# A change to a kernel

A Trainium2 kernel in raw Bass. Each change is traced through the code before it is run; then its result is given, and at the end why.

## The inputs

From the reference program:

~~~python
D_MODEL = 2048
BATCH = 1
SEQ = 256
DEPTH = 1
D_MIX = D_MODEL
D_LRU = D_MIX // 2
D_RWKV = D_MIX - D_LRU
LRU_HEADS = 8
LRU_HEAD_DIM = D_LRU // LRU_HEADS
CONV_WIDTH = 4
LRU_C = 8.0
RWKV_HEAD_DIM = 64
RWKV_HEADS = D_RWKV // RWKV_HEAD_DIM
DECAY_LORA = 64
AAA_LORA = 64
GATE_LORA = 160
RWKV_COLS = 3 * D_RWKV + DECAY_LORA + AAA_LORA + GATE_LORA
IN_COLS = 2 * D_LRU + RWKV_COLS
PEER_HEADS = 8
PEER_NKEYS = 128
PEER_EXPERTS = PEER_NKEYS * PEER_NKEYS
PEER_DQ = 256
PEER_DHALF = PEER_DQ // 2
PEER_TOPK = 16
PEER_BLOCK = 128
NORM_EPS = 1e-6
GN_EPS = 64e-5
kernel_name = "hybrid_rglru_rwkv7_peer"
~~~

The reference program's inputs, by name, type and shape:

~~~text
x: float32 [1, 256, 2048]
norm1_g: float32 [1, 2048]
w_in: float32 [1, 2048, 5408]
conv_w: float32 [1, 4, 1024]
conv_b: float32 [1, 1024]
lru_wa: float32 [1, 8, 128, 128]
lru_ba: float32 [1, 1024]
lru_wi: float32 [1, 8, 128, 128]
lru_bi: float32 [1, 1024]
lru_lambda: float32 [1, 1024]
rwkv_mu: float32 [1, 3360]
rwkv_w0: float32 [1, 1024]
rwkv_w2: float32 [1, 64, 1024]
rwkv_a0: float32 [1, 1024]
rwkv_a2: float32 [1, 64, 1024]
rwkv_g2: float32 [1, 160, 1024]
rwkv_k_k: float32 [1, 1024]
rwkv_k_a: float32 [1, 1024]
rwkv_r_k: float32 [1, 16, 64]
rwkv_lnx_w: float32 [1, 1024]
rwkv_lnx_b: float32 [1, 1024]
w_out: float32 [1, 2048, 2048]
norm2_g: float32 [1, 2048]
peer_wq: float32 [1, 2048, 2048]
peer_keys: float32 [1, 8, 2, 128, 128]
peer_u: float32 [1, 16384, 2048]
peer_v: float32 [1, 16384, 2048]
normf_g: float32 [2048]
~~~

## The kernel

This version passes the check below. Parts that the changes do not touch are left out, as marked.

~~~python
from contextlib import ExitStack
import numpy as np
import concourse.bass as bass
from concourse import mybir
F32 = mybir.dt.float32
F32R = mybir.dt.float32r
U32 = mybir.dt.uint32
BF16 = mybir.dt.bfloat16
ALU = mybir.AluOpType
ACT = mybir.ActivationFunctionType
AX_X = mybir.AxisListType.X
P = 128
SEQ = 256
NT2 = SEQ // P
D = 2048
KC = D // P
PIECE = 1024
D_LRU = 1024
CT = D_LRU // P
LORA_TILES = 3
GROUPS = 4
# ... lines 22 to 25 left out
NR = 5
# ... lines 27 to 38 left out
def w_in_order():
# ... lines 40 to 43 left out
    for g in range(1, GROUPS):
        order += group(g) + lru[3 * (g - 1):3 * g]
    return order + lru[9:]
ORDER = w_in_order()
N_IN = len(ORDER)
N_OUT = KC
N_Q = KC
# ... lines 51 to 53 left out
T_OUT = N_IN
T_Q = T_OUT + N_OUT
T_U = T_Q + N_Q
T_V = T_U + N_U
# ... lines 58 to 71 left out
N_BC = SEQ // BC_TOK
N_GATHER = 6
V_RAWS, V_HIS = 4, 3
V_FIRST = 44
# ... lines 76 to 81 stand in the diff
RWKV_JOBS = ["zw", "za", "gate", "ss", "kb", "bsum", "vt", "bt", "kt",
             "m1_0", "m1_1", "m3_0", "m3_1", "m2_0", "m2_1"]
for _lv in range(1, 6):
    RWKV_JOBS += [f"y{_lv}_0", f"y{_lv}_1"]
    for _half in range(2):
        RWKV_JOBS += [f"{_kind}{_lv}_{_half}" for _kind in (("t", "tt") if _lv < 5 else ("tt",))]
RWKV_JOBS += ["r0", "yc0", "st0", "sa0", "r1", "st1", "sa1", "r2", "yc1", "st2", "sa2", "r3", "sa3"]
RWKV_JOBS += ["yt"]
def psum_plan():
# ... lines 91 to 94 left out
    for g in range(GROUPS):
# ... lines 96 to 105 left out
    for c in range(CT):
# ... lines 107 to 109 left out
    for t in range(N_Q):
        names.append(("tile", T_Q + t, (T_Q + t) % 2))
# ... lines 112 to 118 left out
    for name, i, bank in names:
# ... lines 120 to 125 left out
    for (name, i), (bank, _) in PLAN.items():
# ... lines 127 to 131 left out
def hybrid_layer_kernel(nc, a, out):
    ctx = ExitStack()
    with ctx:
        sems = {}
        def sem(name):
            if name not in sems:
                sems[name] = ctx.enter_context(nc.semaphore(name))
            return sems[name]
# ... lines 140 to 149 left out
        lo = [at(f"lo{i}", [P, PIECE], F32R, raw_at + 4 * PIECE * i) for i in range(NR)]
        hi = [place(f"hi{i}", [P, PIECE], F32R) for i in range(NR)]
        hT_at = base[0]
        hT = place("hT", [P, 2, KC, SEQ], F32R)
        hT_hi, hT_lo = hT[:, 0], hT[:, 1]
# ... lines 155 to 161 left out
        xpad = at("xpad", [P, SEQ + 3], F32, idx_at + 1024)
        diag = [at(f"diag{i}", [P, P], F32, idx_at + o) for i, o in enumerate((448, 2080))]
        mshift_at = base[0]
        mshift = [place(f"mshift{i}", [P, 1 + SEQ]) for i in range(2)]
# ... lines 166 to 170 left out
        def ar(name, first, shape, dt=F32):
            assert first + int(np.prod(shape[1:])) * (2 if dt == BF16 else 4) // 4 <= ARENA_F, name
            return at(name, shape, dt, ARENA + 4 * first)
# ... lines 174 to 188 left out
        wai = nx("wai", [P, 2, CT, P])
        xc = nx("xc", [P, CT, SEQ])
        gate = nx("gate", [P, CT, SEQ])
        yR_hi = nx("yR_hi", [P, CT, SEQ], F32R)
# ... lines 193 to 198 stand in the diff
        inv_at = f[0]
        iP = nx("iP", [P, 2, SEQ])
        kk = nx("kk", [P, 2, SEQ])
        k2 = nx("k2", [P, 2, SEQ])
# ... lines 203 to 240 left out
        TK = TOPK_TILE * SEQ
        qT = [ar(f"qT{i}", TK + i * SEQ, [P, SEQ]) for i in range(2)]
# ... lines 243 to 315 left out
        raw_in = [sem(f"raw_in{i}") for i in range(NR)]
        hi_done, lo_done, mm_done = sem("hi_done"), sem("lo_done"), sem("mm_done")
        block = ctx.enter_context(nc.Block())
        def col(name, i=0, n=1):
            first = COLS[name][0] + i
            return cols[:, first:first + n]
# ... lines 322 to 327 left out
        omu, oka, psp = idxT[:, 0, 0:27], idxT[:, 0, 32:40], idxT[:, 0, 40:48]
        sp = [idxT[:, 0, 48 + 8 * i:56 + 8 * i] for i in range(7)]
        def bank(name, i):
            return ps[:, PLAN[name, i][0]]
        def freed(name, i):
            return free[PLAN[name, i][0]]
        def wait_full(eng, name, i):
            b, n = PLAN[name, i]
            if name == "tile":
                eng.wait_ge(mm_done, 2 * i + 2)
            else:
                eng.wait_ge(full[b], FULLS[name, i])
        def wait_free(eng, name, i):
            b, n = PLAN[name, i]
            if n:
                eng.wait_ge(free[b], n)
        def wait_read(eng, name, i):
            b, n = PLAN[name, i]
            eng.wait_ge(free[b], n + 1)
        def wait_raw(eng, n, it=0, step=2 * NR):
            eng.wait_ge(raw_in[n % NR], it * (16 * step // NR) + 16 * (n // NR + 1))
        def wait_slot(eng, n, it=0, step=2 * NR):
            eng.wait_ge(mm_done, it * step + (n - NR + 1))
        def dest(t):
            kind, c = ORDER[t]
            if kind == "lora":
                return lora[:, c]
            return rkv[(c // 2) % 2][:, "rkv".index(kind), c % 2]
        @block.sync
        def _(sync):
# ... lines 358 to 360 left out
            def load(n, src):
                if n >= NR:
                    sync.wait_ge(mm_done, n - NR + 1)
                sync.dma_start(raw[n % NR][:, :], src).then_inc(raw_in[n % NR], 16)
# ... lines 365 to 377 left out
            def load_v(k):
                i, half = k // 2, k % 2
                cols_v = slice(PIECE * half, PIECE * half + N_V_COLS[half])
                sync.wait_ge(mm_done, 2 * T_V + max(k - 2 * V_RAWS + 1, 0))
# ... lines 382 to 401 left out
            sync.wait_ge(mm_done, 2 * T_V - 4)
            for g in range(N_FIRST):
                load_one_i(g)
            sync.wait_ge(mm_done, 2 * T_V)
# ... lines 406 to 424 left out
        def _(pool):
# ... lines 426 to 444 left out
            pool.wait_ge(sem("yR_lo"), GROUPS)
# ... lines 446 to 463 left out
            def cast_rows(c):
                if c < N_CAST:
                    pool.wait_ge(mm_done, 2 * T_V - 4 + c // 2)
# ... lines 467 to 520 left out
        def _(act):
            def mark(ins, name, value):
                ins.then_inc(sem(name), 1)
                act.wait_ge(sem(name), value)
            def hi_piece(n, it=0, step=2 * NR):
# ... lines 526 to 528 left out
                nc.scalar.activation(hi[n % NR][:, :], raw[n % NR][:, :], ACT.Copy).then_inc(hi_done, 1)
            def norm_root(i):
                act.wait_ge(sem("ssq_done"), i + 1)
                nc.scalar.activation(sd, ssq, ACT.Sqrt, scale=1.0 / D, bias=eps_c).then_inc(
# ... lines 533 to 540 left out
            def turned_hi(job, gain):
                for j in range(8):
                    wait_full(act, job, j)
                    for c in range(2):
                        ins = nc.scalar.activation(hT_hi[:, 2 * j + c], bank(job, j)[
                            :, c * SEQ:(c + 1) * SEQ], ACT.Copy, scale=col(gain, 2 * j + c))
# ... lines 547 to 554 left out
            nc.scalar.activation(sp[1], sp[0], ACT.Exp, scale=-1.0).then_inc(sem("lam_exp"), 1)
            act.wait_ge(sem("lam_u"), 1)
            nc.scalar.activation(sp[3], sp[2], ACT.Ln).then_inc(sem("lam_ln"), 1)
            hi_piece(0)
            hi_piece(1)
            act.wait_ge(sem("cols_in"), 16)
# ... lines 561 to 581 stand in the diff
                if t:
                    result(t - 1)
# ... lines 584 to 590 stand in the diff
                        sem("lora_act"), 1)
            for g in range(GROUPS):
                marks = list(MARKS[g])
                def m(step):
                    if step in ROOM[g]:
                        tile(marks.pop(0))
# ... lines 597 to 599 left out
                for c in range(2):
                    ins = nc.scalar.activation(
                        w65[:, 4 * c:4 * c + 4, 1:65],
                        bank("zw", g)[:, c * SEQ:(c + 1) * SEQ].rearrange("p (k t) -> p k t", t=CHUNK),
                        ACT.Tanh, scale=0.5, bias=hw0[:, 2 * g + c:2 * g + c + 1])
                ins.then_inc(freed("zw", g), 1)
                wait_full(act, "za", g)
                for c in range(2):
                    ins = nc.scalar.activation(aT[:, c], bank("za", g)[:, c * SEQ:(c + 1) * SEQ],
                                               ACT.Tanh, scale=0.5, bias=ha0[:, 2 * g + c:2 * g + c + 1])
                ins.then_inc(freed("za", g), 1)
                wait_full(act, "gate", g)
                nc.scalar.activation(gT[:, :, :].rearrange("p c t -> p (c t)"), bank("gate", g),
                                     ACT.Copy).then_inc(freed("gate", g), 1)
                act.wait_ge(sem("scan_done"), g + 1)
                nc.scalar.activation(iP[:, :, :].rearrange("p c (k t) -> p (c k) t", t=CHUNK),
                                     P65[:, :, 1:65], ACT.Exp, scale=0.5 * EXPM).then_inc(
                    sem("ip_done"), 1)
                act.wait_ge(sem("ip_done"), g + 1)
                nc.scalar.activation(P65[:, :, :], P65[:, :, :], ACT.Exp, scale=-0.5 * EXPM).then_inc(
# ... lines 620 to 626 left out
                for name, dst in (("vt", Vt), ("bt", Bt), ("kt", Kt)):
                    wait_full(act, name, g)
                    nc.scalar.activation(dst[:, :, :, :].rearrange("p c k t -> p (c k t)"),
                                         bank(name, g), ACT.Copy).then_inc(freed(name, g), 1)
                m(4)
                for lv in range(1, 6):
                    for half in range(2):
                        for name, dst in (("t", Tm), ("tt", TT)):
# ... lines 635 to 638 left out
                            nc.scalar.activation(
                                dst[:, 4 * half:4 * half + 4].rearrange("p a b -> p (a b)"),
                                bank(job, g)[:, 0:4 * CHUNK], ACT.Copy).then_inc(freed(job, g), 1)
                for c in range(4):
                    rows = slice(64 * (c % 2), 64 * (c % 2) + 64)
                    wait_full(act, f"r{c}", g)
                    nc.scalar.activation(Rm[rows, :, :].rearrange("p a b -> p (a b)"),
                                         bank(f"r{c}", g)[rows, 0:256], ACT.Copy).then_inc(
# ... lines 647 to 655 left out
                nc.scalar.activation(yR_hi[:, 2 * g:2 * g + 2, :], yT[:, :, :], ACT.Copy).then_inc(
# ... lines 657 to 662 left out
            act.wait_ge(sem("yR_lo"), GROUPS)
            for c in range(CT):
# ... lines 665 to 667 left out
                nc.scalar.activation(li[:, c], bank("lru", c)[:, SEQ:2 * SEQ], ACT.Tanh, scale=0.5,
                                     bias=hbi[:, c:c + 1]).then_inc(freed("lru", c), 1)
            hi_out(4, 4)
            for c in range(CT):
                wait_read(act, "lru", c)
                ins = nc.scalar.activation(la[:, c], lr[:, c], ACT.Exp, scale=nsp[:, c:c + 1],
# ... lines 674 to 676 left out
            for c in range(CT):
                ins = nc.scalar.activation(lt[:, c], lr[:, c], ACT.Tanh, scale=psp[:, c:c + 1],
# ... lines 679 to 685 left out
            nc.scalar.activation(yL_hi[:, :, :], lt[:, :, :], ACT.Copy).then_inc(sem("yL_hi"), 1)
# ... lines 687 to 691 left out
            def scores_out(t):
                wait_full(act, "sub", t)
                nc.scalar.activation(sub[:, :, t, :], bank("sub", t)[:, 0:2 * P].rearrange(
                    "p (a b) -> p a b", a=2), ACT.Copy).then_inc(freed("sub", t), 1)
            for t in range(N_Q):
                hi_piece(2 * (T_Q + t) + 2)
                hi_piece(2 * (T_Q + t) + 3)
                if t >= 2:
# ... lines 700 to 706 stand in the diff
            def scores_in(i):
                wait_full(act, "tile", T_U + i)
                nc.scalar.activation(Zq[:, i // 4, :, i % 4], bank("tile", T_U + i)[:, 0:SEQ],
                                     ACT.Copy).then_inc(sem("z_in"), 1)
            for i in range(N_U):
                if i < N_U - 1:
                    hi_piece(2 * (T_U + i) + 2)
                    hi_piece(2 * (T_U + i) + 3)
# ... lines 715 to 728 left out
                if i == U_FIRST:
                    for q in range(3):
                        wait_full(act, "idx", q)
                        nc.scalar.activation(idxT[:, q], bank("idx", q)[:, 0:SEQ], ACT.Copy).then_inc(
                            freed("idx", q), 1)
            scores_in(N_U - 1)
            def v_hi(k):
# ... lines 736 to 738 left out
                act.wait_ge(mm_done, 2 * T_V + max(k - 2 * V_HIS + 1, 0))
                nc.scalar.activation(vhi[i % V_HIS][:, cols_v], vraw[i % V_RAWS][:, cols_v],
                                     ACT.Copy).then_inc(hi_done, 1)
            def one_hot_jt(g):
                wait_jcast(act, g)
                if g < 2:
                    act.wait_ge(mm_done, 2 * T_V - 3)
# ... lines 746 to 752 left out
            def gates_in(g):
                act.wait_ge(sem("gates_made"), g + 1)
                nc.scalar.activation(
                    Zq[:, :, TOK4 * g:TOK4 * g + TOK4, :].rearrange(
                        "p q t k -> p q (t k)").rearrange("p q (k t) -> p q k t", k=4),
                    gate_bank(g).rearrange("p (t q k) -> p q k t", t=TOK4, k=4), ACT.Copy).then_inc(
                    sem("gates_placed"), 1)
            def weights_turned(t):
                act.wait_ge(sem("wT_out"), t + 1)
                nc.scalar.activation(wT[:, t], sum_bank(t)[:, 0:P], ACT.Copy).then_inc(
                    sem("wT_in"), 1)
            act.wait_ge(sem("p_made"), 1)
            for s in range(N_TOK4 + S_LAG + 1):
                if s % 2 == 0 and s + 1 < N_TOK4:
                    one_hot_jt(s + 1)
                if s % 4 == 1 and 5 <= s <= N_TOK4 + 1:
                    b = (s - 5) // 4
                    act.wait_ge(sem("picks_summed"), 4 * b + 4)
                    nc.scalar.activation(wgt[:, 16 * b:16 * b + 16], wgt[:, 16 * b:16 * b + 16],
                                         ACT.Gelu_apprx_tanh).then_inc(sem("gelu_done"), 1)
# ... lines 773 to 778 left out
            def act_hi(q, part=slice(0, 4)):
                if q >= 2:
                    act.wait_ge(mm_done, 2 * T_V + 8 * (q - 1))
                nc.scalar.activation(
                    a_hi[q % 2][:, part, :].rearrange("p k (g t) -> p k g t", t=TOK4),
                    Zq[:, q].rearrange("p t k -> p (t k)").rearrange(
                        "p (g k t) -> p k g t", k=4, t=TOK4)[:, part], ACT.Copy).then_inc(
# ... lines 786 to 802 left out
        def _(dve):
# ... lines 804 to 809 left out
            def mark(ins, name, value):
                ins.then_inc(sem(name), 1)
                dve.wait_ge(sem(name), value)
            def out_of(ins, name, i):
                ins.then_inc(freed(name, i), 1)
                wait_read(dve, name, i)
            def lo_piece(n, it=0, step=2 * NR):
                dve.wait_ge(hi_done, it * step + (n + 1))
                V.tensor_tensor(lo[n % NR][:, :], raw[n % NR][:, :], hi[n % NR][:, :].bitcast(F32),
                                ALU.subtract).then_inc(lo_done, 1)
# ... lines 820 to 822 left out
            def stt(o, i0, s, i1, op0, op1):
                return V.scalar_tensor_tensor(out=o, in0=i0, scalar=s, in1=i1, op0=op0, op1=op1)
# ... lines 825 to 830 left out
            def sum_squares(i):
                dve.wait_ge(sem("squares_done"), 8 * i)
                V.tensor_reduce(ssq, ssq8.rearrange("p (t j) -> p t j", t=NT2), AX_X,
                                ALU.add).then_inc(sem("ssq_done"), 1)
            def turned_lo(job, gain):
                for j in range(8):
# ... lines 837 to 841 left out
                    ins.then_inc(freed(job, j), 1)
# ... lines 843 to 863 left out
            mark(ts(sp[2], sp[1], 1.0, None, ALU.add), "lam_u", 1)
            link(ts(sp[4], sp[2], -1.0, None, ALU.add))
# ... lines 866 to 869 left out
            link(V.tensor_tensor(sp[4], sp[4], sp[3], ALU.add))
            link(stt(sp[4], sp[5], 0.0, sp[4], ALU.max, ALU.add))
# ... lines 872 to 878 left out
            mark(ins, "identb_done", 1)
# ... lines 880 to 882 left out
            def result(t):
                kind, c = ORDER[t]
                if kind == "xb":
                    wait_read(dve, "tile", t)
                    link(ts(xc[:, c], xpad[:, 3:3 + SEQ], col("conv_w", 3 * CT + c), col("conv_b", c),
                            ALU.mult, ALU.add))
                    link(stt(xc[:, c], xpad[:, 2:2 + SEQ], col("conv_w", 2 * CT + c), xc[:, c],
                             ALU.mult, ALU.add))
                    link(stt(xc[:, c], xpad[:, 1:1 + SEQ], col("conv_w", CT + c), xc[:, c],
                             ALU.mult, ALU.add))
                    mark(stt(xc[:, c], xpad[:, 0:SEQ], col("conv_w", c), xc[:, c],
# ... lines 894 to 903 stand in the diff
                    result(t - 1)
            for t in range(9):
                tile(t)
                if t == 4:
                    dve.wait_ge(sem("lora_act"), 2)
                    mark(ts(lora[:, 1:3], lora[:, 1:3], 0.5, 0.5, ALU.mult, ALU.add), "lora_done", 1)
# ... lines 910 to 919 left out
            for g in range(GROUPS):
                marks = list(MARKS[g])
                def m(step):
                    if step in ROOM[g]:
                        tile(marks.pop(0))
                def cg(name, c):
                    return col(name, 2 * g + c)
                R, K, Vv = (rkv[g % 2][:, i] for i in range(3))
                m(0)
                mark(V.memset(w65[:, :, 0:1], 0.0), "w65_ready", g + 1)
                for c in range(2):
                    link(ts(kk[:, c], K[:, c], cg("k_k", c), None, ALU.mult))
                mark(V.tensor_tensor(sq[:, :, :], kk[:, :, :], kk[:, :, :], ALU.mult), "sq_done", g + 1)
                wait_read(dve, "zw", g)
                link(ts(w65[:, :, 1:65], w65[:, :, 1:65], 1.0, None, ALU.add))
# ... lines 935 to 941 left out
                mark(V.tensor_copy(sq[:, :, :].rearrange("p c (k i) -> p (c k) i", i=64),
                                   kn[:, :].unsqueeze(2).broadcast_to([P, 8, 64])), "kn_done", g + 1)
                wait_read(dve, "za", g)
                link(ts(aT[:, :, :], aT[:, :, :], 0.5, 0.5, ALU.mult, ALU.add))
                for c in range(2):
                    link(ts(k2[:, c], aT[:, c], cg("k_a", c), oka[:, 2 * g + c:2 * g + c + 1],
                            ALU.mult, ALU.add))
# ... lines 949 to 951 left out
                for c in range(2):
                    ins = stt(rk[:, c], R[:, c], cg("r_k", c), k2[:, c], ALU.mult, ALU.mult)
                mark(ins, "rk_done", g + 1)
                m(2)
                wait_full(dve, "kb", g)
                out_of(V.tensor_tensor(kk[:, :, :].rearrange("p c t -> p (c t)"),
# ... lines 958 to 960 left out
                mark(V.tensor_tensor(bt[:, :, :], bb[:, :, :], iP[:, :, :], ALU.mult), "bk_done", g + 1)
                dve.wait_ge(sem("p_done"), g + 1)
                link(stt(ARt[:, 0].rearrange("p c (k t) -> p (c k) t", t=CHUNK),
                         kk[:, :, :].rearrange("p c (k t) -> p (c k) t", t=CHUNK), -1.0,
                         P65[:, :, 0:64], ALU.mult, ALU.mult))
                mark(V.tensor_tensor(ARt[:, 1].rearrange("p c (k t) -> p (c k) t", t=CHUNK),
                                     R.rearrange("p c (k t) -> p (c k) t", t=CHUNK),
                                     P65[:, :, 1:65], ALU.mult), "ar_done", g + 1)
                m(3)
# ... lines 970 to 975 stand in the diff
                    return V.tensor_tensor(
                        dst, bank(job, g).rearrange("p (n w q) -> p n w q", n=4, w=2),
                        mU.unsqueeze(1).broadcast_to([P, 4, 2, CHUNK]), ALU.mult)
                for par in range(2):
# ... lines 980 to 983 left out
                    out_of(masked(f"m1_{par}", L1[:, mine]), f"m1_{par}", g)
                    wait_full(dve, f"m3_{par}", g)
                    out_of(V.tensor_tensor(
                        Tm[:, mine, :], bank(f"m3_{par}", g)[:, 0:4 * CHUNK].rearrange(
                            "p (n q) -> p n q", n=4), mask_b(m0, 4), ALU.mult), f"m3_{par}", g)
                    V.tensor_tensor(Tm[:, mine, :], Tm[:, mine, :], mask_b(idc[:, :], 4), ALU.add)
                    mark(V.tensor_tensor(TT[:, mine, :], TT[:, mine, :], mask_b(idc[:, :], 4), ALU.add),
                         "first_inverse", 2 * g + par + 1)
# ... lines 992 to 998 stand in the diff
                        wait_full(dve, job, g)
                        out_of(V.tensor_tensor(Ym[:, 4 * half:4 * half + 4],
                                               bank(job, g)[:, 0:4 * CHUNK].rearrange(
                                                   "p (a q) -> p a q", a=4),
                                               mask_b(masks[:, 3 + lv], 4), ALU.mult), job, g)
                    if lv < 3:
                        lo_piece(2 * mid + 1 + lv)
                    if lv == 3:
                        result(mid - 1)
                for c in range(4):
# ... lines 1009 to 1015 left out
                    out_of(V.tensor_copy(SA[rows, c // 2].rearrange("p a b -> p (a b)"),
                                         bank(f"sa{c}", g)[rows, 0:256]), f"sa{c}", g)
                    if c < 3:
                        wait_full(dve, f"st{c}", g)
                        out_of(V.tensor_tensor(ST[(c + 1) % 2][:, :, :],
# ... lines 1021 to 1023 left out
                    if c % 2:
# ... lines 1025 to 1028 left out
                        link(V.tensor_reduce(gsum[:, t], yp, AX_X, ALU.add))
                        out_of(stt(yd, gsum[:, t].unsqueeze(2).broadcast_to([P, 4, 64]), -1.0 / 64, yp,
                                   ALU.mult, ALU.add), f"yc{t}", g)
                        link(V.tensor_tensor(ysq[:, :, :], yd, yd, ALU.mult))
                        mark(V.tensor_reduce(gvar[:, t], ysq[:, :, :], AX_X, ALU.add),
                             "gvar_done", 2 * g + t + 1)
                    m(6 + c)
                    if c == 2:
# ... lines 1037 to 1042 stand in the diff
                             cg("lnb", c), ALU.mult, ALU.add)
                out_of(ins, "yt", g)
                link(V.tensor_tensor(yT[:, :, :], yT[:, :, :], bon[:, :, :], ALU.add))
                mark(V.tensor_tensor(yT[:, :, :], yT[:, :, :], gT[:, :, :], ALU.mult), "y_f32", g + 1)
                dve.wait_ge(sem("yR_hi"), g + 1)
                mark(V.tensor_tensor(yR_lo[:, 2 * g:2 * g + 2, :], yT[:, :, :],
                                     yR_hi[:, 2 * g:2 * g + 2, :].bitcast(F32), ALU.subtract),
                     "yR_lo", g + 1)
            result(N_IN - 1)
# ... lines 1052 to 1055 left out
            wait_read(dve, "lru", CT - 1)
            link(stt(li[:, :, :], li[:, :, :], 1.0, xc[:, :, :], ALU.add, ALU.mult))
# ... lines 1058 to 1061 left out
            mark(stt(lt[:, :, :], lr[:, :, :], 1.0, lt[:, :, :], ALU.add, ALU.mult), "om_done", 1)
            lo_out(5, 6)
            dve.wait_ge(sem("om_root"), 1)
            link(stt(li[:, :, :], li[:, :, :], 0.5, lt[:, :, :], ALU.mult, ALU.mult))
            for c in range(CT):
# ... lines 1067 to 1074 stand in the diff
                                 ALU.subtract), "yL_lo", 1)
            lo_out(13, 2 * N_OUT + 1)
            dve.wait_ge(sem("x2_in"), 16)
            for q, (t, j) in enumerate(SUM_ORDER):
                dve.wait_ge(mm_done, 2 * T_Q - 1 + q // 4)
                xs = x2[:, t, j * 512:(j + 1) * 512]
                V.tensor_tensor(xs, xs, bank("out", 4 * t + j), ALU.add).then_inc(
                    freed("out", 4 * t + j), 1)
            sum_squares(1)
# ... lines 1084 to 1090 stand in the diff
                lo_piece(n)
# ... lines 1092 to 1099 stand in the diff
                        lambda: (link(V.match_replace(tmp, vals[:, 0:8], src, NEG)),
                                 link(V.max(vals[:, 8:16], tmp)),
                                 link(V.max_index(idx[:, 8:16], vals[:, 8:16], tmp)))]
            def head_steps(h, t):
# ... lines 1104 to 1106 left out
                def sums():
                    link(V.tensor_copy(sif[:, t, :, h, :], tk_si[:, :, :]))
                    link(V.tensor_tensor(
                        tk_cand[:, :, :], tk_sv[:, 0].unsqueeze(2).broadcast_to([P, TOPK, TOPK]),
                        tk_sv[:, 1].unsqueeze(1).broadcast_to([P, TOPK, TOPK]), ALU.add))
# ... lines 1112 to 1120 left out
            for i in range(4):
                wait_read(dve, "sub", N_Q - 4 + i)
            steps = [step for t in range(NT2) for h in range(HEADS) for step in head_steps(h, t)]
            piece = 2 * T_U + 2
            while steps:
                u_lo(piece)
                for _ in range(1 + piece % 2):
                    if steps:
                        steps.pop(0)()
# ... lines 1130 to 1207 left out
            def v_lo(k):
# ... lines 1209 to 1211 left out
                V.tensor_tensor(vlo[i % V_RAWS][:, cols_v], vraw[i % V_RAWS][:, cols_v],
                                vhi[i % V_HIS][:, cols_v].bitcast(F32), ALU.subtract).then_inc(lo_done, 1)
            def one_hot_jt(g):
                wait_jcast(dve, g)
                if g < 2:
                    dve.wait_ge(mm_done, 2 * T_V - 3)
# ... lines 1218 to 1221 left out
            def chosen(g):
                dve.wait_ge(sem("picks_out"), g + 1)
                wait_one_i(dve, g)
                pb = pick_bank(g).rearrange("p (t i) -> p t i", t=TOK4)
                V.tensor_tensor(pb, pb, one_i(g)[:, :, :], ALU.mult).then_inc(
                    sem("picks_chosen"), 1)
            def summed(g):
                dve.wait_ge(sem("picks_chosen"), g + 1)
                V.tensor_reduce(wgt[:, TOK4 * g:TOK4 * g + TOK4],
                                pick_bank(g).rearrange("p (t i) -> p t i", t=TOK4), AX_X,
                                ALU.add).then_inc(sem("picks_summed"), 1)
# ... lines 1233 to 1277 left out
            for q, (t, j) in enumerate(SUM_ORDER):
                dve.wait_ge(mm_done, 2 * (T_V + N_V) - 1 + q // 4)
                xs = xr[:, t, V_CUTS[j]:V_CUTS[j + 1]]
                V.tensor_tensor(xs, xs, sums[:, t] if j == 3 else
                                ps[:, 3 * t + j, 0:V_CUTS[j + 1] - V_CUTS[j]], ALU.add).then_inc(
# ... lines 1283 to 1286 left out
            for q in range(4):
                part = slice((q % 2) * PIECE, (q % 2 + 1) * PIECE)
                stt(xr[:, q // 2, part], xr[:, q // 2, part], rs[:, q // 2:q // 2 + 1], gf[:, part],
                    ALU.mult, ALU.mult).then_inc(sem("y_done"), 1)
        @block.tensor
        def _(pe):
            def mm(o, lhsT, rhs, start, stop):
                return nc.tensor.matmul(o, lhsT, rhs, start=start, stop=stop, skip_group_check=True)
            def project(n, o, turning=None):
                half = n % 2
                for k in range(8):
                    kc = 8 * half + k
# ... lines 1299 to 1307 stand in the diff
                if half == 0 and first == 0:
# ... lines 1309 to 1321 stand in the diff
                if 0 in pieces:
# ... lines 1323 to 1341 stand in the diff
                    for w, lhsT, s, e in ((hi[n % NR], ah, start, False), (lo[n % NR], ah, False, False),
                                          (hi[n % NR], al, False, stop)):
                        for j in range(2):
                            ins = mm(banks(t, j), lhsT, w[:, j * 512:(j + 1) * 512], s, e)
                ins.then_inc(mm_done, 1)
            def turn(i, job, rows):
                pe.wait_ge(sem("diag_done"), 2 * i + 2)
                for j in range(8):
                    wait_free(pe, job, j)
                    for c in range(2):
                        for t in range(NT2):
                            kc = 2 * j + c
                            ins = mm(bank(job, j)[:, c * SEQ + t * P:c * SEQ + (t + 1) * P],
                                     rows[:, t, kc * P:(kc + 1) * P], diag[t][:, :],
# ... lines 1356 to 1358 left out
            for t in range(9):
                tile(t, turning=None if t else "x1")
# ... lines 1361 to 1364 left out
            for g in range(GROUPS):
                marks = list(MARKS[g])
                def m(step, pieces=(0, 1)):
                    if step in ROOM[g]:
                        tile(marks[0], pieces=pieces)
                        if 1 in pieces:
                            marks.pop(0)
# ... lines 1372 to 1381 left out
                for c in range(2):
                    izw = mm(ozw[:, c * SEQ:(c + 1) * SEQ], wa2[0:64, chans(c)], lora[0:64, 0],
                             c == 0, c == 1)
                    iza = mm(oza[:, c * SEQ:(c + 1) * SEQ], wa2[64:128, chans(c)], lora[64:128, 0],
# ... lines 1386 to 1388 left out
                o = job("gate")
                for c in range(2):
                    for k in range(2):
                        ins = mm(o[:, c * SEQ:(c + 1) * SEQ], g2[:, k, chans(c)], lora[:, 1 + k],
                                 c == 0 and k == 0, c == 1 and k == 1)
                done(ins, "gate")
# ... lines 1395 to 1397 left out
                for c in range(2):
                    for t in range(NT2):
                        q = 2 * c + t
                        ins = mm(o[:, 2 * q:2 * q + 2], sq[:, c, t * P:(t + 1) * P], blk[:, 0:P:64],
# ... lines 1402 to 1406 left out
                for q in range(4):
                    ins = mm(o[:, q * P:(q + 1) * P],
                             sq[:, q // 2, (q % 2) * P:(q % 2 + 1) * P], ident[:, :], q == 0, q == 3)
                done(ins, "kb")
                m(3)
# ... lines 1412 to 1417 stand in the diff
                        pe.wait_ge(sem("bk_done"), g + 1)
                    for c in range(2):
                        for t in range(NT2):
                            q = 2 * c + t
# ... lines 1422 to 1427 left out
                def scores(kind, width, lhs, rhs):
                    outs = [job(f"{kind}_{par}") for par in range(2)]
                    for c in range(2):
                        for t in range(NT2):
                            for q in range(2):
# ... lines 1433 to 1436 left out
                                for par in range(2):
# ... lines 1438 to 1440 left out
                                    ins.append(mm(o, lhs(half_rows(par), c, tok),
                                                  rhs(half_rows(par), c, tok), first, last))
                    for par in range(2):
                        done(ins[par], f"{kind}_{par}")
# ... lines 1445 to 1447 left out
                mid = marks.pop(0)
# ... lines 1449 to 1456 left out
                for lv in range(1, 6):
                    for half in range(2):
# ... lines 1459 to 1461 left out
                        if lv > 1:
                            wait_read(pe, f"t{lv - 1}_{half}", g)
# ... lines 1464 to 1472 left out
                    for half in range(2):
                        wait_read(pe, f"y{lv}_{half}", g)
                        if lv > 1:
                            wait_read(pe, f"tt{lv - 1}_{half}", g)
# ... lines 1477 to 1552 left out
            pe.wait_ge(sem("conv_done"), CT)
# ... lines 1554 to 1559 left out
            def out_piece(c, half):
# ... lines 1561 to 1570 left out
                pe.wait_ge(lo_done, n + 1)
                rows_out(n, yh[:, c % CT], yl[:, c % CT],
# ... lines 1573 to 1576 left out
            for c in range(4, CT):
# ... lines 1578 to 1583 left out
            def key_scores(t):
                wait_free(pe, "sub", t)
                pe.wait_ge(sem("keys_in"), 16)
                wait_read(pe, "tile", T_Q + t)
                for tt in range(NT2):
                    ins = mm(bank("sub", t)[:, tt * P:(tt + 1) * P], qT[t % 2][:, tt * P:(tt + 1) * P],
                             keysT[:, t], tt == 0, tt == 1)
                ins.then_inc(full[PLAN["sub", t][0]], 1)
            for t in range(N_Q):
                tile(T_Q + t, turning=None if t else "x2")
                if t:
                    key_scores(t - 1)
            key_scores(N_Q - 1)
            for i in range(N_U):
                if i == U_FIRST:
                    pe.wait_ge(sem("sel_done"), 1)
                    for q in range(3):
                        wait_free(pe, "idx", q)
                        for t in range(NT2):
# ... lines 1603 to 1609 stand in the diff
                    pe.wait_ge(sem("picks_summed"), g - 2)
                for k in range(TOK4):
                    ins = mm(pick_bank(g)[:, k * P:(k + 1) * P], one_jt(g)[:, k],
                             Zq[:, :, TOK4 * g + k, :], k == 0, k == TOK4 - 1)
                ins.then_inc(sem("picks_out"), 1)
            def gates(g):
# ... lines 1616 to 1619 left out
                for k in range(TOK4):
                    ins = mm(gate_bank(g)[:, k * P:(k + 1) * P], oneJ[g % N_ONEJ][:, k], oneG[g % 2][:, k],
# ... lines 1622 to 1627 left out
            for i in range(N_U - NR, N_U):
                wait_read(pe, "tile", T_U + i)
# ... lines 1630 to 1639 left out
            for i in range(N_V):
                pe.wait_ge(sem("alo_done"), i + 1 if i < 4 else 4 + i // 4)
                for half in range(2):
                    pe.wait_ge(lo_done, 2 * (T_V + i) + half + 1)
# ... lines 1644 to 1651 left out
                    ins.then_inc(mm_done, 1)
# ... lines 1653 to 1675 left out
def kernel(**inputs):
# ... lines 1677 to 1683 left out
    for t, (kind, c) in enumerate(ORDER):
# ... lines 1685 to 1704 left out
    for name, arr in arrays.items():
        arr = np.ascontiguousarray(arr)
        fed[f"in_{name}"] = arr
        aps[name] = nc.dram_tensor(f"in_{name}", arr.shape, _mybir.dt.from_np(arr.dtype),
                                   kind="ExternalInput").ap()
# ... lines 1710 to 1713 left out
~~~

## The check

Each version is built for the chip and then run in the instruction-level simulator with its race detector on. The run must end, and the outputs must be finite and agree with the reference within bounds. A version can fail by a data race, a semaphore race, a deadlock, NaN or inf, wrong values, a read of memory that it has not written, or a refusal by the build. The simulator fills memory that was never written with NaN and refuses most reads of bytes that still belong to an earlier tile.

## Change 1, to the kernel above

~~~diff
--- before.py
+++ after.py
@@ -76,6 +76,7 @@
 N_ONEJ, N_ONEI = 4, 10
 N_FIRST, N_CAST = 4, 4
 PICKS = HEADS * TOPK
+RESULTS = [sum(kind != "xb" for kind, _ in ORDER[:t]) for t in range(N_IN + 1)]
 SHIFTED = [t for t, (kind, _) in enumerate(ORDER) if kind in ("lora", "r", "k", "v")]
 MU = {t: {"r": 0, "k": CT, "v": 2 * CT, "lora": 3 * CT}[ORDER[t][0]] + ORDER[t][1] for t in SHIFTED}
 MARKS = [range(9, 18), range(18, 27), range(27, 36), range(36, N_IN)]
@@ -193,6 +194,7 @@
         yR_lo = nx("yR_lo", [P, CT, SEQ], F32R)
         rkv = [nx(f"rkv{i}", [P, 3, 2, SEQ]) for i in range(2)]
         lora = nx("lora", [P, 3, SEQ])
+        zt = [ar(f"zt{i}", 31000 + SEQ * i, [P, SEQ]) for i in range(2)]
         group_at = f[0]
         w65 = nx("w65", [P, 8, 65])
         aT = nx("aT", [P, 2, SEQ])
@@ -561,21 +563,17 @@
             turned_hi("x1", "g1")
             def result(t):
                 kind, c = ORDER[t]
-                wait_full(act, "tile", t)
-                pb = bank("tile", t)[:, 0:SEQ]
-                if kind == "xb":
-                    if c:
-                        act.wait_ge(sem("conv_done"), c)
-                    nc.scalar.activation(xpad[:, 3:3 + SEQ], pb, ACT.Copy).then_inc(freed("tile", t), 1)
-                elif kind == "gate":
-                    nc.scalar.activation(gate[:, c], pb, ACT.Gelu_apprx_tanh).then_inc(
-                        freed("tile", t), 1)
-                else:
+                if kind == "gate":
+                    wait_read(act, "tile", t)
+                    nc.scalar.activation(gate[:, c], zt[t % 2][:, :], ACT.Gelu_apprx_tanh).then_inc(
+                        sem("result_in"), 1)
+                elif kind != "xb":
                     q = SHIFTED.index(t)
+                    wait_read(act, "tile", t)
                     if q >= 2:
-                        wait_read(act, "tile", SHIFTED[q - 2])
-                    nc.scalar.activation(mshift[q % 2][:, 1:1 + SEQ], pb, ACT.Copy,
-                                         scale=col("mu", MU[t])).then_inc(sem("mu_done"), 1)
+                        act.wait_ge(sem("shifted_done"), q - 1)
+                    nc.scalar.activation(mshift[q % 2][:, 1:1 + SEQ], zt[t % 2][:, :], ACT.Copy,
+                                         scale=col("mu", MU[t])).then_inc(sem("result_in"), 1)
             def tile(t):
                 hi_piece(2 * t + 2)
                 hi_piece(2 * t + 3)
@@ -584,7 +582,7 @@
             for t in range(9):
                 tile(t)
                 if t == 3:
-                    wait_read(act, "tile", 2)
+                    act.wait_ge(sem("shifted_done"), 3)
                     nc.scalar.activation(lora[0:64, 0], lora[0:64, 0], ACT.Tanh).then_inc(
                         sem("lora_act"), 1)
                     nc.scalar.activation(lora[:, 1:3], lora[:, 1:3], ACT.Tanh, scale=0.5).then_inc(
@@ -700,7 +698,7 @@
                     scores_out(t - 2)
                 wait_full(act, "tile", T_Q + t)
                 nc.scalar.activation(qT[t % 2][:, :], bank("tile", T_Q + t)[:, 0:SEQ], ACT.Copy).then_inc(
-                    freed("tile", T_Q + t), 1)
+                    sem("z_in"), 1)
             scores_out(N_Q - 2)
             scores_out(N_Q - 1)
             act.wait_ge(sem("x2_out"), 16)
@@ -894,10 +892,19 @@
                              ALU.mult, ALU.add), "conv_done", c + 1)
                 elif kind != "gate":
                     q = SHIFTED.index(t)
-                    dve.wait_ge(sem("mu_done"), q + 1)
-                    out_of(stt(dest(t), bank("tile", t)[:, 0:SEQ], omu[:, MU[t]:MU[t] + 1],
-                               mshift[q % 2][:, 0:SEQ], ALU.mult, ALU.add), "tile", t)
+                    dve.wait_ge(sem("result_in"), RESULTS[t + 1])
+                    mark(stt(dest(t), zt[t % 2][:, :], omu[:, MU[t]:MU[t] + 1],
+                             mshift[q % 2][:, 0:SEQ], ALU.mult, ALU.add), "shifted_done", q + 1)
+            def add_halves(t):
+                wait_full(dve, "tile", t)
+                if RESULTS[max(t - 1, 0)]:
+                    dve.wait_ge(sem("result_in"), RESULTS[t - 1])
+                z = xpad[:, 3:3 + SEQ] if ORDER[t][0] == "xb" else zt[t % 2][:, :]
+                V.tensor_reduce(z, bank("tile", t).rearrange("p (a t) -> p t a", a=2), AX_X,
+                                ALU.add).then_inc(freed("tile", t), 1)
             def tile(t):
+                if t:
+                    add_halves(t - 1)
                 lo_piece(2 * t + 2)
                 lo_piece(2 * t + 3)
                 if t:
@@ -970,6 +977,8 @@
                 wait_full(dve, "bsum", g)
                 out_of(V.tensor_tensor(bon[:, :, :].rearrange("p c t -> p (c t)"), bank("bsum", g),
                                        Vv.rearrange("p c t -> p (c t)"), ALU.mult), "bsum", g)
+                mid = marks.pop(0)
+                add_halves(mid - 1)
                 def mask_b(mask, n):
                     return mask.unsqueeze(1).broadcast_to([P, n, CHUNK])
                 def masked(job, dst):
@@ -992,7 +1001,6 @@
                 for par in range(2):
                     wait_full(dve, f"m2_{par}", g)
                     out_of(masked(f"m2_{par}", L2[:, 4 * par:4 * par + 4]), f"m2_{par}", g)
-                mid = marks.pop(0)
                 for lv in range(1, 6):
                     for half in range(2):
                         job = f"y{lv}_{half}"
@@ -1037,6 +1045,8 @@
                         unit_rows(g, 0)
                 unit_rows(g, 1)
                 dve.sem_inc(sem("y_rows_done"), 1)
+                if g == GROUPS - 1:
+                    add_halves(N_IN - 1)
                 wait_full(dve, "yt", g)
                 for c in range(2):
                     ins = ts(yT[:, c], bank("yt", g)[:, c * SEQ:(c + 1) * SEQ], cg("lnw", c),
@@ -1067,8 +1077,7 @@
                 link(V.tensor_tensor_scan(lr[:, c], la[:, c], li[:, c], 0.0, ALU.mult, ALU.add))
                 if c < 6:
                     lo_out(7 + c, 7 + c)
-            for c in range(CT):
-                wait_read(dve, "tile", ORDER.index(("gate", c)))
+            dve.wait_ge(sem("result_in"), RESULTS[N_IN])
             mark(V.tensor_tensor(lt[:, :, :], lr[:, :, :], gate[:, :, :], ALU.mult), "yL_f32", 1)
             dve.wait_ge(sem("yL_hi"), 1)
             mark(V.tensor_tensor(yL_lo[:, :, :], lt[:, :, :], yL_hi[:, :, :].bitcast(F32),
@@ -1084,7 +1093,7 @@
             diagonals(1)
             turned_lo("x2", "g2")
             def z_add(i):
-                dve.wait_ge(sem("z_in"), i + 1)
+                dve.wait_ge(sem("z_in"), N_Q + i + 1)
                 V.tensor_tensor(Zq[:, i // 4, :, i % 4], bank("tile", T_U + i)[:, SEQ:2 * SEQ],
                                 Zq[:, i // 4, :, i % 4], ALU.add).then_inc(freed("tile", T_U + i), 1)
             def u_lo(n):
@@ -1092,8 +1101,16 @@
                 i = n // 2 - T_U - 3
                 if n % 2 and i >= 0:
                     z_add(i)
+            def q_add(t):
+                dve.wait_ge(sem("z_in"), t + 1)
+                V.tensor_tensor(qT[t % 2][:, :], bank("tile", T_Q + t)[:, SEQ:2 * SEQ], qT[t % 2][:, :],
+                                ALU.add).then_inc(freed("tile", T_Q + t), 1)
             for n in range(2 * T_Q + 2, 2 * T_U + 2):
                 lo_piece(n)
+                if n % 2 and n // 2 - T_Q >= 2:
+                    q_add(n // 2 - T_Q - 2)
+            q_add(N_Q - 2)
+            q_add(N_Q - 1)
             def top16(vals, idx, src, tmp):
                 return [lambda: (link(V.max(vals[:, 0:8], src)),
                                  link(V.max_index(idx[:, 0:8], vals[:, 0:8], src))),
@@ -1299,9 +1316,9 @@
                     if turning and kc % 2 == 0:
                         wait_read(pe, turning, kc // 2)
                     wh, wl = (w[n % NR][:, k * P:(k + 1) * P] for w in (hi, lo))
-                    mm(o, wh, hT_hi[:, kc], half == 0 and k == 0, False)
-                    mm(o, wh, hT_lo[:, kc], False, False)
-                    ins = mm(o, wl, hT_hi[:, kc], False, half == 1 and k == 7)
+                    mm(o.rearrange("p (a t) -> p a t", a=2), wh, hT[:, :, kc], half == 0 and k == 0,
+                       False)
+                    ins = mm(o[:, 0:SEQ], wl, hT_hi[:, kc], False, half == 1 and k == 7)
                 ins.then_inc(mm_done, 1)
             def tile_part(t, half, first, last):
                 n = 2 * t + half
@@ -1309,13 +1326,12 @@
                     wait_free(pe, "tile", t)
                 if first == 0:
                     pe.wait_ge(lo_done, n + 1)
-                o = bank("tile", t)[:, 0:SEQ]
+                o = bank("tile", t)
                 for k in range(first, last):
                     kc = 8 * half + k
                     wh, wl = (w[n % NR][:, k * P:(k + 1) * P] for w in (hi, lo))
-                    mm(o, wh, hT_hi[:, kc], kc == 0, False)
-                    mm(o, wh, hT_lo[:, kc], False, False)
-                    ins = mm(o, wl, hT_hi[:, kc], False, kc == 15)
+                    mm(o.rearrange("p (a t) -> p a t", a=2), wh, hT[:, :, kc], kc == 0, False)
+                    ins = mm(o[:, 0:SEQ], wl, hT_hi[:, kc], False, kc == 15)
                 if last == 8:
                     ins.then_inc(mm_done, 1)
             def tile(t, turning=None, pieces=(0, 1)):
@@ -1323,19 +1339,7 @@
                     wait_free(pe, "tile", t)
                 for n in (2 * t + q for q in pieces):
                     pe.wait_ge(lo_done, n + 1)
-                    project(n, bank("tile", t)[:, 0:SEQ], turning)
-            def wide_tile(t):
-                wait_free(pe, "tile", t)
-                for half in range(2):
-                    n = 2 * t + half
-                    pe.wait_ge(lo_done, n + 1)
-                    for k in range(8):
-                        kc = 8 * half + k
-                        wh, wl = (w[n % NR][:, k * P:(k + 1) * P] for w in (hi, lo))
-                        mm(bank("tile", t).rearrange("p (a t) -> p a t", a=2), wh, hT[:, :, kc],
-                           kc == 0, False)
-                        ins = mm(bank("tile", t)[:, 0:SEQ], wl, hT_hi[:, kc], False, kc == KC - 1)
-                    ins.then_inc(mm_done, 1)
+                    project(n, bank("tile", t), turning)
             def rows_out(n, act_hi, act_lo, banks, start, stop):
                 for t in range(NT2):
                     ah, al = (x[:, t * P:(t + 1) * P] for x in (act_hi, act_lo))
@@ -1412,6 +1416,7 @@
                 o = job("bsum")
                 pe.wait_ge(sem("rk_done"), g + 1)
                 done(mm(o, blk, rk[:, :, :].rearrange("p c t -> p (c t)"), True, True), "bsum")
+                pe.wait_ge(sem("shifted_done"), LORA_TILES + 6 * (g + 1))
                 for name, src in (("vt", vv), ("bt", bt), ("kt", kt)):
                     o = job(name)
                     if name == "bt":
@@ -1603,7 +1608,7 @@
                             ins = nc.tensor.transpose(bank("idx", q)[:, t * P:(t + 1) * P], sel[:, t, q],
                                                       ident[:, :])
                         ins.then_inc(full[PLAN["idx", q][0]], 1)
-                wide_tile(T_U + i)
+                tile(T_U + i)
             def picks(g):
                 pe.wait_ge(sem(f"oneJT_made{g % 2}"), g // 2 + 1)
                 if g >= 3:
~~~

### Trace

1. Hunks in order.
 - `RESULTS[t]`: count of non-xb tiles in `ORDER[:t]`.
 - `zt`: two [128,256] fp32 buffers at arena words 31000 and 31256.
 - ACT `result`: reads `zt` instead of PSUM; increments `result_in`.
 - ACT lora step: waits `shifted_done` 3.
 - ACT q tiles: copy signals `z_in`, no longer frees the bank.
 - DVE `result`: waits `result_in`, marks `shifted_done`. New `add_halves` folds the bank's two 256-column halves and frees it.
 - DVE `mid` is popped earlier, with `add_halves(mid - 1)`; `add_halves(N_IN - 1)` stands before `yt`.
 - DVE gate wait becomes `RESULTS[N_IN]`.
 - `z_add` waits `N_Q + i + 1`; new `q_add`, called in the loop and twice after it.
 - PE: `project` and `tile_part` write 512 columns per high-weight matmul; `wide_tile` goes; new `shifted_done` wait before `vt`.

2. Sizes. `N_IN` is 3 + 6 + 3·(6+3) + 7 = 43, which agrees with MARKS[3] = range(36, 43). Then T_OUT = 43, T_Q = 59, T_U = 75, N_Q = 16. `RESULTS` has 44 entries, so `RESULTS[N_IN]` is a legal index.

3. Is the wide matmul legal? The output is 512 fp32 columns, one 2 KiB bank, which the Trainium skill gives as the limit for one matmul. `start` falls on the first matmul, which covers all 512 columns. The later `wl` matmuls add to columns 0 to 255, where the bits are set. The removed `wide_tile` had the same form. The fold `tensor_reduce(z, bank.rearrange("p (a t) -> p t a"))` has one PSUM input and 256 sums per partition, legal for VectorE.

4. Is `zt` reused too early? `add_halves(t)` writes `zt[t % 2]`, last used by t-2.
 - t=0 and t=1 have no earlier user; `RESULTS[0]` is 0, so there is no wait.
 - t=2 waits `result_in` ≥ `RESULTS[1]` = 1, tile 0's ACT read.
 - In general `RESULTS[t - 1]` covers tiles 0 to t-2.
 - DVE's own read in `result(t - 2)` ended under `mark(..., "shifted_done", ...)`.
 
 That closes the reuse. Which other arena tensors cover words 31000 to 31511 is in left-out lines.

5. Does DVE read its own fold unfinished? For shifted tiles it waits `RESULTS[t + 1]`; ACT increments only after `wait_read(act, "tile", t)`, which follows the fold. For xb tiles `wait_read(dve, "tile", t)` stands before the convolution. `xpad` is rewritten only after the previous convolution's `mark` on `conv_done`. Both reads are ordered.

6. `mshift`: ACT for q waits `shifted_done` ≥ q-1, which is the mark of q-2. Tile 2's mark gives 3, so the lora wait of 3 is met in DVE `tile(3)`. Correct.

7. The bank's free signal no longer means that `rkv` is written, so PE needs another order before it transposes V. The new wait is 3 + 6(g+1): 9 for g=0, met by `result(8)` in DVE `tile(9)`; 27 for g=3, met by tile 32 inside MARKS[2]. It holds without a cycle on the printed lines.

8. Can ACT and DVE wait on each other? ACT `result(t - 1)` now needs DVE `add_halves(t - 1)`, at the head of DVE `tile(t)`. `m(4)` on ACT needs `add_halves(mid - 1)`, which DVE issues ahead of the m1 work; PE's `m(3)` runs before `bsum`, so the needed bank is full. In the c loop ACT copies `r{c}` first and DVE reaches `m(6 + c)` after `sa{c}`. The remaining ACT `m` calls are in left-out lines; no cycle shows.

9. The q tiles. ACT copies columns 0 to 255 into `qT[t % 2]` and raises `z_in` to t+1. DVE `q_add(t)` waits that value, adds columns 256 to 511 in place, and frees the bank. PE `key_scores(t)` waits `wait_read(pe, "tile", T_Q + t)`. For one call per tile this is ordered. Are there exactly 16 calls?

10. Run `for n in range(2 * T_Q + 2, 2 * T_U + 2)`: n goes from 120 to 151.
 - n=121: 60-59 = 1, no call.
 - n=123: 61-59 = 2, `q_add(0)`.
 - n=135: 67-59 = 8, `q_add(6)`.
 - n=149: 74-59 = 15, `q_add(13)`.
 - n=151: 75-59 = 16, `q_add(14)`.
 
 After the loop stand `q_add(N_Q - 2)` = `q_add(14)` and `q_add(15)`. Tile 14 is therefore added twice, 17 calls in all.

11. What orders the second `q_add(14)`? Its only wait is `z_in` ≥ 15, already met. The first call ends in `.then_inc(freed("tile", T_Q + 14), 1)` with no wait on DVE, and the second follows directly, reading and writing `qT[0]`. The Trainium skill says that consecutive VectorE instructions are not safe for a read after a write without a semaphore.

12. Other engines meet it too. The first call's free increment lets PE run `key_scores(14)`, which reads `qT[0]` as `lhsT` while the second call writes it. The same increment satisfies `wait_free` for tile T_U = 75, in the same bank as tile 73 (both odd), so PE may write that bank while the second call reads columns 256 to 511. Nothing printed orders either pair.

13. Later effects: `qT[0]` may hold the low half twice, giving wrong scores for head-half 14. The extra increment leaves `free[1]` one too high, so later waits on that bank pass a step early. These come after the unordered accesses.

14. `z_add` at `N_Q + i + 1`: ACT raises `z_in` 16 times for q tiles, then once per score tile, all in ACT order. This count is right.

15. Weighing: the fold, `zt` and `shifted_done` changes close on printed lines. The duplicated `q_add(14)` happens on every schedule, and its accesses to `qT[0]` and the bank have no order against the first call, the key-score matmul or the next tile. The race should be reported before a wrong value or a stray count shows. The forecast is a data race.

Verdict before the run: it fails with a data race (chance of passing: 4 in 100).

### Result

The version failed with a data race.

~~~text
RaceCondition: Single-core race (core 0)
READ(qT0_138) without proper synchronization with prior op WRITE(qT0_138) which is DVE instruction #656, but this READ is only synchronized with DVE instructions through #650.
Prior Instruction I-8217 : DVE TensorTensor wait:S[z_in]>=15 out=[dt.float32@qT0_138_set:[[256, 128], [1, 256]]] in=[dt.float32@ps_set+768:[[4096, 128], [1, 256]], dt.float32@qT0_138_set:[[256, 128], [1, 256]]] op=AluOpType.add  update:S[bank_free1]++1
Current Instruction I-8219 : DVE TensorTensor wait:S[z_in]>=15 out=[dt.float32@qT0_138_set:[[256, 128], [1, 256]]] in=[dt.float32@ps_set+768:[[4096, 128], [1, 256]], dt.float32@qT0_138_set:[[256, 128], [1, 256]]] op=AluOpType.add  update:S[bank_free1]++1
~~~

## Trying a fix

Steps 10 and 11 found this: I-8217 and I-8219 are the two `q_add(14)` calls, both waiting `z_in` ≥ 15, reading `ps_set+768` (bank 1, column 256) and updating `qT0_138`. Dropping the call after the loop leaves 16 calls.

~~~diff
--- before.py
+++ after.py
@@ -1110,5 +1110,4 @@
                 if n % 2 and n // 2 - T_Q >= 2:
                     q_add(n // 2 - T_Q - 2)
-            q_add(N_Q - 2)
             q_add(N_Q - 1)
             def top16(vals, idx, src, tmp):
~~~

The loop makes `q_add(0)` to `q_add(14)` and the remaining line makes `q_add(15)`, so each tile is added and its bank freed once. `key_scores` and the ACT copies then keep their order through `free`, `full` and `z_in`, with no new wait that could close a cycle. Left-out lines, such as the arena around `zt`, could still hide a wrong value, but the run passed the projections without a report. Chance of passing: 88 in 100.

The patched version passed the check.

The run confirms that one `q_add(15)` after the loop is enough; it was made in the simulator, not on a chip. The patch cures the fault: each q tile is added once and frees its bank once. It gives up no part of the change and adds no wait. Ending the `q_add` calls of the loop at 13 and keeping both calls after it would also do.

## Why change 1 failed

The rule that decides the case is in the Trainium skill: program order on VectorE does not make a read after a write safe without a semaphore. Before the change, one ACT copy filled each `qT` buffer and freed the bank, and no printed DVE line touched `qT`.

A chip can be harmed. Where the second read of `qT0` is fresh, the `hT_lo` product enters `qT0` twice; where it is stale, the second write only repeats the first sum. The first increment also releases `key_scores(14)`, which reads `qT0` unordered with the second write. A chip was not run.

The trace in hindsight. The forecast before the run was right, and steps 10 and 11 decided it.

The printed lines show part of step 12 false, and step 15 repeats it. PE calls `key_scores(N_Q - 1)` before `tile(T_U + i)`, and that call waits for the free increment of `q_add(15)`, which DVE issues after the second `q_add(14)`. Tile 75 therefore cannot write the bank under that read; of the two pairs only the one with `key_scores(14)` has no order. Steps 2, 4, 8 and 12 lean on left-out lines: `group` and `lru`, the arena's other tenants, the remaining ACT `m` calls, and the bank plan for tile 75, where "(both odd)" assumes that U tiles follow the parity printed only for q tiles.

The message settles the DVE pair. The `key_scores(14)` read of step 12 and the surplus `free[1]` of step 13 were not reported. Both depend on the second `q_add(14)`, so the patched version lacks them. Its pass in the simulator supports the closures of steps 4 to 8 there; no chip was run.

To carry over. When a change adds a lagged in-place accumulate inside a pipelined loop with drain calls after it, work out the index of the loop's last call and check that the drain starts at the next one; a repeated index can add its term twice and signals once too often, and on VectorE with neither a wait nor an explicit drain instruction between the calls it also races with itself.
